# A change to a kernel

A Trainium2 kernel in Tile for eight cores. Each change is traced through the code before it is run; then its result is given, and at the end why.

## The inputs

From the reference program:

~~~python
D_MODEL = 1024
BATCH = 1
SEQ = 512
DEPTH = 2
GRID_W = 64
CTX_LEN = 256
N_MIXERS = 2
N_A = (DEPTH + 1) // 2
N_B = DEPTH // 2
MLA_HEADS = 8
QK_NOPE = 128
QK_ROPE = 64
V_DIM = 128
QK_DIM = QK_NOPE + QK_ROPE
Q_LORA = 384
KV_LORA = 256
ROPE_THETA = 10000.0
Q_BLOCK = 128
GM_CHUNK = 128
GM_GROUPS = 8
GM_HALF = 2 * D_MODEL
GM_GROUP_DIM = GM_HALF // GM_GROUPS
FFN_HIDDEN = 4 * D_MODEL
N_MOD = 6
EPS = 1e-6
kernel_name = "hybrid_mla_gmlp_prefix_dit"
_drawn_inputs = setup_float32
def setup_float32(seed: int = 0) -> dict:
    key = jax.random.key(0)
    ks = jax.random.split(key, 32)
    D = D_MODEL
    def nrm(k, shape, scale):
        return jax.random.normal(k, shape, jnp.float32) * scale
    def gain(k, shape):
        return 1.0 + 0.05 * jax.random.normal(k, shape, jnp.float32)
    return {
        "x": nrm(ks[0], (BATCH, SEQ, D), 1.0),
        "c": nrm(ks[1], (BATCH, D), 1.0),
        "ctx": nrm(ks[2], (BATCH, CTX_LEN, D), 1.0),
        "c_ctx": nrm(ks[3], (D,), 1.0),
        "ada_w": nrm(ks[4], (DEPTH, D, N_MOD * D), 0.5 * D ** -0.5),
        "ada_b": nrm(ks[5], (DEPTH, N_MOD * D), 0.01),
        "norm_mix_g": gain(ks[6], (DEPTH, D)),
        "norm_ffn_g": gain(ks[7], (DEPTH, D)),
        "mla_wq_a": nrm(ks[8], (N_A, D, Q_LORA), D ** -0.5),
        "mla_q_a_norm": gain(ks[9], (N_A, Q_LORA)),
        "mla_wq_b": nrm(ks[10], (N_A, Q_LORA, MLA_HEADS * QK_DIM), Q_LORA ** -0.5),
        "mla_wkv_a": nrm(ks[11], (N_A, D, KV_LORA + QK_ROPE), D ** -0.5),
        "mla_kv_a_norm": gain(ks[12], (N_A, KV_LORA)),
        "mla_wkv_b": nrm(ks[13], (N_A, KV_LORA, MLA_HEADS * (QK_NOPE + V_DIM)), KV_LORA ** -0.5),
        "mla_q_norm": gain(ks[14], (N_A, QK_DIM)),
        "mla_k_norm": gain(ks[15], (N_A, QK_DIM)),
        "mla_wo": nrm(ks[16], (N_A, MLA_HEADS * V_DIM, D), (MLA_HEADS * V_DIM) ** -0.5),
        "gm_w_in": nrm(ks[17], (N_B, D, 2 * GM_HALF), D ** -0.5),
        "gm_ln_g": gain(ks[18], (N_B, GM_HALF)),
        "gm_ln_b": nrm(ks[19], (N_B, GM_HALF), 0.02),
        "gm_ws": nrm(ks[20], (N_B, GM_GROUPS, GM_CHUNK, GM_CHUNK), GM_CHUNK ** -0.5),
        "gm_bs": gain(ks[21], (N_B, GM_GROUPS, GM_CHUNK)),
        "gm_w_out": nrm(ks[22], (N_B, GM_HALF, D), GM_HALF ** -0.5),
        "ffn_w1": nrm(ks[23], (DEPTH, D, FFN_HIDDEN), D ** -0.5),
        "ffn_w2": nrm(ks[24], (DEPTH, FFN_HIDDEN, D), FFN_HIDDEN ** -0.5),
    }
def setup_float32(seed=0):
    import zlib
    import numpy as np
    out = dict(_drawn_inputs(seed))
    spreads = {}
    factors = {'ctx': 5.172,
     'norm_mix_g': 3.273,
     'mla_q_a_norm': 8.0,
     'mla_kv_a_norm': 8.0,
     'mla_q_norm': 8.0,
     'mla_k_norm': 8.0,
     'gm_ln_g': 5.787,
     'gm_ln_b': 25.782,
     'gm_bs': 5.685,
     'norm_ffn_g': 4.388}
    for name, (base, spread) in spreads.items():
        noise = np.random.default_rng([zlib.crc32(name.encode()), seed]).standard_normal(out[name].shape)
        drawn = base * np.exp(spread * noise) if base else spread * noise
        out[name] = __import__('jax').numpy.asarray(drawn.astype(out[name].dtype))
    for name, factor in factors.items():
        out[name] = (out[name] * factor).astype(out[name].dtype)
    return out
def setup_inputs():
    return {k: jnp.asarray(v).astype(jnp.bfloat16) for k, v in setup_float32(0).items()}
~~~

## The kernel

This version passes the check below. Parts that the changes do not touch are left out, as marked.

~~~python
from contextlib import ExitStack
import numpy as np
import concourse.bass as bass
from concourse import mybir
BF = mybir.dt.bfloat16
F16 = mybir.dt.float16
F32 = mybir.dt.float32
I32 = mybir.dt.int32
AF = mybir.ActivationFunctionType
OP = mybir.AluOpType
AX = mybir.AxisListType
EPS = 1e-6
QSC = 1.0 / 16.0
def input_shard_spec():
    a = ("core_a", "core_b", "hbm")
    return {
        "ctx": (None, a, None),
        "c": (None, a),
        "c_ctx": (a,),
        "ada_w": (None, a, None),
        "ffn_w1": (None, None, a),
        "ffn_w2": (None, a, None),
# ... lines 23 to 30 left out
def _rope_table():
    tok = np.arange(512)
    row, col = (tok // 64).astype(np.float32), (tok % 64).astype(np.float32)
    inv = (np.float32(10000.0) ** (-np.arange(0, 32, 2, dtype=np.float32) / 32)).astype(np.float32)
    ar, ac = row[:, None] * inv[None], col[:, None] * inv[None]
    ang = np.concatenate([ar, ar, ac, ac], axis=-1)
    return np.concatenate([np.cos(ang).T, np.sin(ang).T], axis=0).astype(np.float32)
def _const_table():
    import ml_dtypes
    out = np.zeros((128, 384), np.float32)
    out[:, 0:128] = np.eye(128)
    e = np.eye(64)
    out[:, 128:256] = np.block([[e, e], [e, e]])
    p = np.zeros((64, 64))
    for j in range(64):
        p[j ^ 16, j] = 1
    out[0:64, 256:384] = np.concatenate([e, p], axis=1)
    return out.astype(ml_dtypes.bfloat16)
def kernel(tc, ins, outs):
    nc = tc.nc
    V, A, G, PE, SY = nc.vector, nc.scalar, nc.gpsimd, nc.tensor, nc.sync
    rope_d = nc.inline_tensor(_rope_table(), name="rope_tab")
    const_d = nc.inline_tensor(_const_table(), name="const_tab")
    ET = mybir.EngineType
    def dep(inst, on, why):
        tc.add_manual_dep(inst.ins, on.ins.name,
                          mybir.DependencyInfo(mybir.DependencyClass.Sync, mybir.DependencyReason.DATA), reason=why)
    with tc.sbuf_pool(name="wts", bufs=1) as wp, tc.sbuf_pool(name="work", bufs=2) as wk, \
            ExitStack() as phase:
        ps = phase.enter_context(tc.psum_pool(name="ps", bufs=4))
        mp = phase.enter_context(tc.sbuf_pool(name="mla", bufs=1))
        def T(shape, dt, name):
            return wp.tile(shape, dt, name=name)
        def M(shape, dt, name, bufs=1):
            return mp.tile(shape, dt, name=name, bufs=bufs)
        def W(shape, dt, name):
            return wk.tile(shape, dt, name=name)
        def bank(name="bk"):
            return ps.tile([128, 512], F32, name=name, tag="bank", bufs=4)
        def dbank(name="db"):
            return ps.tile([128, 1024], F32, name=name, tag="dbank", bufs=2)
# ... lines 72 to 77 left out
        pesr = T([128, 8, 96], BF, "pesr")
        qr = T([128, 8, 3, 64], F16, "qr")
        orr = [T([128, 8, 32], F16, f"orr{s}") for s in range(2)]
        hr = [[[T([128, 8, 32, 4], F16, f"hr{i}{s}{h}") for h in range(2)] for s in range(2)] for i in range(2)]
        pr = [[[T([128, 8, 4, 32], BF, f"pr{i}{s}{h}") for h in range(2)] for s in range(2)] for i in range(2)]
        pieces = ((0, 2), (2, 2), (4, 2), (6, 1), (7, 1))
        prq = [T([128, 8, n, 32], BF, f"prq{q}") for q, (_, n) in enumerate(pieces)]
        lnr = [T([128, 8, 4], F32, f"lnr{s}") for s in range(2)]
        wo = T([128, 8, 1024], BF, "wo")
        f0 = T([128, 8, 1024], BF, "f0")
        outr = [wo, f0]
        shared = [m1r, m2r, m3r, m4r, kvr, kpr, pesr, qr, *orr, wo, f0, *lnr, *prq]
        for grp in (hr, pr):
            for i in range(2):
                for s in range(2):
                    shared += grp[i][s]
        ada1 = M([128, 2048], BF, "ada1")
        ada2 = M([128, 4096], BF, "ada2")
# ... lines 96 to 105 left out
        tabo = M([128, 96], F32, "tabo")
        def kp(ap):
            return ap.rearrange("(k p) f -> p k f", p=128)
        def col(ap):
            return ap.rearrange("(p o) -> p o", o=1)
        V.memset(pesr[:], 0.0)
        with tc.collective(replica_groups=[list(range(8))], shared_outs=[t[:] for t in shared], sems=47) as cc, \
                tc.manual_schedule(engines={ET.PE, ET.Pool, ET.DVE, ET.Activation, ET.SP}):
            sem_i = [0]
            def bcast(out, in_, repeat=None, rearrange=None):
                s = cc.sems[sem_i[0]]
                sem_i[0] += 1
                kw = dict(repeat=repeat) if repeat else dict(rearrange=rearrange)
                inc = cc.remote_dma_broadcast_einops(out, in_, remote_sem=s, **kw)
                cc.wait_inc(s, inc, acquire=[out])
            def load(out, in_, gate=None):
                i = SY.dma_start(out=out, in_=in_)
                if gate is not None:
                    dep(i, gate, "load gate")
                return i
            A.dma_start(out=ccol[:, 0:1], in_=col(ins["c"][0]))
            A.dma_start(out=ada1[:, 1024:2048], in_=ins["ada_w"][0, :, 1024:2048])
            A.preload_act_table_set("natural_log_exp_and_others")
            A.dma_start(out=cst[:], in_=const_d[:])
            A.dma_start(out=brow[:], in_=ins["ada_b"][:].rearrange("l (k p) -> (l k) p", p=128))
            SY.dma_start(out=ada1[:, 0:1024], in_=ins["ada_w"][0, :, 0:1024])
            pid = SY.partition_id()
            SY.dma_start(out=xs[0:64, :],
# ... lines 134 to 167 left out
            def rstd_act(out, ms, scale):
                A.activation(out, ms, AF.Ln, bias=epsc[:], scale=scale)
                A.activation(out, out, AF.Exp, scale=-0.5)
            def warm(pool, n, w=512):
                p = pool()
                for _ in range(n):
                    PE.matmul(p[:, 0:w], lhsT=onb[:], rhs=one5[:, 0:w], start=True, stop=True)
# ... lines 175 to 188 left out
            pv = ps.tile([128, 1024], BF, name="pv", tag="bank", bufs=4)
# ... lines 190 to 202 left out
            px = ps.tile([128, 8, 96], BF, name="px", tag="bank", bufs=4)
# ... lines 204 to 217 left out
            pv = ps.tile([128, 1024], BF, name="pv", tag="bank", bufs=4)
            warm(bank, 3, 256)
            PE.transpose(pv[:, 0:37], rows[:], idb[0:37, 0:37])
            pv2 = ps.tile([128, 1024], BF, name="pv2", tag="bank", bufs=4)
# ... lines 222 to 230 left out
            warm(bank, 4, 256)
            def rot_cols(eng, t, base, lo, hi):
                src = t[:, lo:hi, base:base + 64].rearrange("p k (g h i) -> p k g h i", g=2, h=2)
                dst = t[:, lo:hi, base + 64:base + 128].rearrange("p k (g h i) -> p k g h i", g=2, h=2)
                eng.tensor_scalar(dst[:, :, :, 0, :], src[:, :, :, 1, :], -1.0, None, OP.mult)
                eng.tensor_copy(dst[:, :, :, 1, :], src[:, :, :, 0, :])
# ... lines 237 to 286 left out
            def qproj(t):
                for k in range(8):
                    PE.matmul(pq[:, 64 * t:64 * t + 64], lhsT=wa[:, k, 128 * t:128 * t + 128],
                              rhs=hT[:, k, 0:64], start=(k == 0), stop=(k == 7))
# ... lines 291 to 329 left out
            class Modulation:
                def __init__(self, w, nb, recv, lo, name, alloc):
                    self.w, self.nb, self.recv, self.lo, self.name = w, nb, recv, lo, name
                    self.p = alloc()
                def mms(self, lo, hi):
                    for j in range(lo, hi):
                        PE.matmul(self.p[:, j:j + 1], lhsT=self.w[:, 128 * j:128 * j + 128], rhs=cT[:, 0:1],
                                  start=True, stop=True)
                def send(self):
                    nb, lo = self.nb, self.lo
                    sm = T([128, nb], F32, self.name + "s")
                    V.scalar_tensor_tensor(sm[:], bcol[:, lo:lo + nb], 0.125, self.p[:, 0:nb], OP.mult, OP.add)
                    bcast(self.recv[:], sm[:], repeat="R p f -> S p R f")
            def modsum(nb, recv, name):
                m = T([128, nb], F32, name)
                V.tensor_reduce(out=m[:], in_=recv[:].rearrange("p r f -> p f r"), axis=AX.X, op=OP.add)
                return m
# ... lines 347 to 349 left out
            def ffn_views(t, l):
                w1, w2 = kp(ins["ffn_w1"][l]), kp(ins["ffn_w2"][l])
                tv = t[:, 0:4, :].rearrange("p a b -> p (a b)").rearrange("p (k f) -> p k f", k=8)
                return tv, t[:, 4:8, :], w1, w2
            w10, w20, w1d, w2d = ffn_views(f0, 0)
            def load_w10(j, gate=None):
                load(w10[:, 2 * j:2 * j + 2, :], w1d[:, 2 * j:2 * j + 2, :], gate)
# ... lines 357 to 365 left out
            def load_ada3(j, gate=None):
                load(ada3[:, 1024 * j:1024 * j + 1024], ins["ada_w"][1, :, 1024 * j:1024 * j + 1024], gate)
            def ktok(b, g):
                return kpr[:, :, 32 * g:32 * g + 32] if b == 2 else kvr[:, :, b, 32 * g:32 * g + 32]
# ... lines 370 to 389 left out
            def qmm(s, h):
                for b in range(3):
                    PE.matmul(pq_[s][:, 256 * h:256 * h + 256], lhsT=wqb[:, b, 128 * h:128 * h + 128],
                              rhs=qr[:, :, b, 32 * s:32 * s + 32], start=(b == 0), stop=(b == 2))
# ... lines 394 to 396 left out
            def kstat(g):
                o = slice(256 * g, 256 * g + 256)
                p = pks[:, o] if g < 2 else pk2[:, 0:256]
                PE.matmul(p, lhsT=onb[:], rhs=sqk[:, o], start=True, stop=False)
                PE.matmul(p, lhsT=e0[:], rhs=pesr[:, :, 32 * g:32 * g + 32], start=False, stop=True)
# ... lines 402 to 414 left out
            def qnope(s):
                o = slice(256 * s, 256 * s + 256)
                V.tensor_copy(qn[:, o], pq_[s][:, 0:256])
                G.tensor_tensor(sqn[:, o], qn[:, o], qn[:, o], OP.mult)
            def qrope(s):
                o = slice(256 * s, 256 * s + 256)
                V.tensor_tensor(qp[:, o], pq_[s][:, 256:512], tabq[:, o], OP.mult)
                A.activation(sqp[:, o], pq_[s][0:64, 256:512], AF.Square)
# ... lines 423 to 430 left out
            def scores(t):
                S = dbank()
                for g in range(3):
                    PE.matmul(S[:, 256 * g:256 * g + 256], lhsT=qn[:, 128 * t:128 * t + 128],
                              rhs=kn[:, 256 * g:256 * g + 256], start=True, stop=False)
                    PE.matmul(S[:, 256 * g:256 * g + 256], lhsT=qp[:, 128 * t:128 * t + 128], rhs=ktok(2, g),
                              start=False, stop=True)
                Ss[t] = S
            def top(t):
                Sp = mp.tile([128, 768], F32, name="Sp", bufs=2)
                mx = wk.tile([128, 1], F32, name="mx")
                V.tensor_tensor_reduce(out=Sp[:], in0=Ss[t][:, 0:768], in1=rk[:], scale=1.0, scalar=-3.0e38,
                                       op0=OP.mult, op1=OP.max, accum_out=mx[:])
                nmx = wk.tile([128, 1], F32, name="nmx")
                V.tensor_scalar(nmx[:], mx[:], srq[t // 2][:, t % 2:t % 2 + 1], -1.0, OP.mult, OP.mult)
                Sps[t], nms[t] = Sp, nmx
            def expo(t):
                P = mp.tile([128, 768], F16, name="P", bufs=3)
                sm = M([128, 1], F32, f"sm{t}")
                A.activation(P[:], Sps[t][:], AF.Exp, bias=nms[t][:], scale=srq[t // 2][:, t % 2:t % 2 + 1], accum_out=sm[:])
                Ps[t] = (P, sm)
            def normp(t):
                sm = Ps[t][1]
                V.reciprocal(sm[:], sm[:])
                dgs[t] = M([128, 128], F16, f"dgs{t}")
                if t == 3:
                    A.activation(dgs[t][:], idf[:], AF.Copy, scale=sm[:])
                else:
                    G.tensor_scalar(dgs[t][:], idf[:], sm[:], None, OP.mult)
            def flip(t, pp):
                s, u = divmod(t, 2)
                if u == 0:
                    PTs[s] = mp.tile([128, 6, 256], F16, name="PT", bufs=2)
                for b in range(6):
                    PE.transpose(pp[:, b, :], Ps[t][0][:, 128 * b:128 * b + 128], idf[:])
                return pp
            def values(s):
                po = bank()
                for b in (4, 5, 0, 1, 2, 3):
                    PE.matmul(po[:, 0:256], lhsT=vv[:, b, :], rhs=PTs[s][:, b, :], start=(b == 4), stop=(b == 3))
                return po
            rss = {}
            def scaled(s):
                pb = bank()
                for u in range(2):
                    PE.matmul(pb[:, 128 * u:128 * u + 128], lhsT=onh1[:], rhs=dgs[2 * s + u][:], start=True, stop=True)
                rs = W([128, 256], F32, "rs")
                A.copy(rs[:], pb[:, 0:256])
                rss[s] = rs
            def normed(s, po):
                i = V.tensor_tensor(osb[:, 256 * s:256 * s + 256], po[:, 0:256], rss[s][:], OP.mult)
                bcast(orr[s][:], osb[:, 256 * s:256 * s + 256].rearrange("p (r t) -> p r t", r=8),
                      rearrange="R p S f -> S p R f")
                return i
            pqs = [bank(), bank()]
            srq = [M([128, 2], F32, f"srq{s}") for s in range(2)]
            def qstat(s):
                for t in range(2):
                    o = slice(256 * s + 128 * t, 256 * s + 128 * t + 128)
                    PE.matmul(pqs[s][:, t:t + 1], lhsT=sqn[:, o], rhs=onb[:, 0:1], start=True, stop=False)
                    PE.matmul(pqs[s][:, t:t + 1], lhsT=sqp[:, o], rhs=onb[0:64, 0:1], start=False, stop=True)
                A.activation(srq[s][:], pqs[s][:, 0:2], AF.Ln, bias=epsc[:], scale=1.0 / 192)
                A.activation(srq[s][:], srq[s][:], AF.Exp, bias=lnqs[:], scale=-0.5)
# ... lines 494 to 505 left out
            def vmm(js):
                for j in js:
                    g, h = divmod(j, 2)
                    for b in range(2):
                        PE.matmul(pvs[j // 4][:, 128 * (j % 4):128 * (j % 4) + 128],
                                  lhsT=ckc[:, b, g, 128 * h:128 * h + 128],
                                  rhs=wkvb[:, b, 128:256], start=(b == 0), stop=(b == 1))
# ... lines 513 to 517 left out
            def pbank():
                return ps.tile([128, 6, 128], F16, name="pp", tag="bank", bufs=4)[:]
# ... lines 520 to 533 left out
            pt = ps.tile([128, 2048], F16, name="db", tag="dbank", bufs=2)
# ... lines 535 to 553 left out
            def project1(u, pw, bs):
                for b in bs:
                    for h in range(8):
                        PE.matmul(pw[:, 32 * b:32 * b + 32], lhsT=wo[:, h, 512 * u + 128 * b:512 * u + 128 * b + 128],
                                  rhs=orr[1][:, h, :], start=(h == 0), stop=(h == 7))
            def gated1(u, pw):
                o = slice(4 * u, 4 * u + 4)
                x1t = W([128, 128], F32, "red")[:].rearrange("p (a b) -> p a b", a=4)
                V.tensor_tensor(x1t, pw[:, 0:128].rearrange("p (a b) -> p a b", a=4),
                                m2[:, o].unsqueeze(2).broadcast_to([128, 4, 32]), OP.mult)
                V.tensor_tensor(x1[1][:, o, :], x1t, xT[:, o, 32:64], OP.add)
            def project(s):
                for b in range(8):
                    pw = bank()
                    for h in range(8):
                        PE.matmul(pw[:, 0:32], lhsT=wo[:, h, 128 * b:128 * b + 128], rhs=orr[s][:, h, :],
                                  start=(h == 0), stop=(h == 7))
                    V.scalar_tensor_tensor(x1[s][:, b, :], pw[:, 0:32], m2[:, b:b + 1],
                                           xT[:, b, 32 * s:32 * s + 32], OP.mult, OP.add)
            project(0)
            class Norm:
                def __init__(self, s, x, gain, shift, dst, *pb):
                    self.pb = pb
                    self.s, self.x, self.gain, self.shift, self.dst = s, x, gain, shift, dst
                    self.sq = W([128, 8, 32], BF, "sq")
                def square(self, h):
                    A.activation(self.sq[:, 4 * h:4 * h + 4, :], self.x[:, 4 * h:4 * h + 4, :], AF.Square)
                def xgain(self):
                    self.xg = W([128, 8, 32], F32, "xg")
                    G.tensor_tensor(self.xg[:], self.x[:], self.gain.unsqueeze(2).broadcast_to([128, 8, 32]), OP.mult)
                def rstd_a(self):
                    pn = bk[0](*self.pb)
                    for k in range(8):
                        PE.matmul(pn[:, 0:32], lhsT=onb[:], rhs=self.sq[:, k, :], start=(k == 0), stop=(k == 7))
                    r = W([128, 32], F32, "nr")
                    rstd_act(r[:], pn[:, 0:32], 1.0 / 1024)
                    self.r = r[:]
                def rstd_p1(self):
                    self.pn = pn = bk[0](*self.pb)
                    for k in range(8):
                        PE.matmul(pn[0:32, 0:1], lhsT=self.sq[:, k, :], rhs=onb[:, 0:1], start=(k == 0), stop=(k == 7))
                def rstd_p1b(self):
                    ms = W([32, 1], F32, "ms")
                    V.tensor_scalar(ms[:], self.pn[0:32, 0:1], 1.0 / 1024, EPS, OP.mult, OP.add)
                    rt = W([32, 1], F32, "rt")
                    G.tensor_tensor(rt[:], ms[:], half[0:32, 0:1], OP.pow)
                    self.rt = rt
                def diag(self):
                    self.dg = W([32, 32], F16, "dg")
                    V.tensor_scalar(self.dg[:], idf[0:32, 0:32], self.rt[:], None, OP.mult)
                def rstd_p2(self):
                    PE.matmul(self.pn[:, 64:96], lhsT=onh, rhs=self.dg[:], start=True, stop=True)
                    self.r = self.pn[:, 64:96]
                def send(self, h):
                    lo, n = [(0, 4), (4, 4)][h] if len(self.dst) == 2 else [(0, 2), (2, 2), (4, 4)][h]
                    o = slice(lo, lo + n)
                    xn = W([128, 4, 32], F32, "xn")[:, 0:n, :]
                    V.tensor_tensor(xn, self.xg[:, o, :], self.r.unsqueeze(1).broadcast_to([128, n, 32]), OP.mult)
                    hs = W([128, 32, n], F16, f"hs{lo}{n}")
                    i = V.tensor_tensor(hs[:].rearrange("p t k -> p k t"), xn,
                                        self.shift[:, o].unsqueeze(2).broadcast_to([128, n, 32]), OP.add)
                    bcast(self.dst[h][:].rearrange("p r t k -> p r (t k)"), hs[:].rearrange("p t k -> p (t k)"),
                          repeat="R p f -> S p R f")
                    return i
            def start_norm(n):
                n.square(0)
                n.square(1)
                n.xgain()
            def reduce_v(dst, x, recv, h):
                t = W([128, 128], F32, "red")
                V.tensor_reduce(out=t[:], in_=recv[h][:].rearrange("p r a b -> p (a b) r"), axis=AX.X, op=OP.add)
                V.tensor_tensor(dst[:, 4 * h:4 * h + 4, :].rearrange("p a b -> p (a b)"), t[:],
                                x[:, 4 * h:4 * h + 4, :].rearrange("p a b -> p (a b)"), OP.add)
            def mids(n, x, recv):
                def first():
                    reduce_v(n.x, x, recv, 0)
                    n.square(0)
                def second():
                    reduce_v(n.x, x, recv, 1)
                def third():
                    n.square(1)
                    n.xgain()
                return first, second, third
# ... lines 637 to 658 left out
            nB = Norm(1, x1[1], gf[0][:], shf0, hr[0][1], 0)
            start_norm(nB)
            phase.close()
            pp2 = phase.enter_context(tc.psum_pool(name="ps2", bufs=8, reuse_waits="tile"))
            def bank2(i):
                return pp2.tile([128, 512], F32, name=f"k{i}", tag=f"k{i}", bufs=1)
            bk[0] = bank2
            for i in range(8):
                bank2(i)
            lp = phase.enter_context(tc.sbuf_pool(name="late", bufs=1, reuse_waits="tile"))
            def L(shape, dt, name, bufs=1):
                return lp.tile(shape, dt, name=name, bufs=bufs)
            ada4 = L([128, 3072], BF, "ada4")
            win = L([128, 8, 512], BF, "win")
            wout = L([128, 2, 1024], BF, "wout")
            f1 = L([128, 8, 1024], BF, "f1")
            w11, w21, w1e, w2e = ffn_views(f1, 1)
            def hview(h, k):
                t, j = (h[k // 4], k % 4) if len(h) == 2 else (h[min(k // 2, 2)], k % 4 if k > 3 else k % 2)
                return t[:, :, :, j].rearrange("p r t -> p (r t)")
            class Out:
                def __init__(self, w, src, nk, gate, dst):
                    self.w, self.src, self.nk, self.gate, self.dst = w, src, nk, gate, dst
                def piece(self, q, banks):
                    b0, nb = pieces[q]
                    part = W([128, 8, nb, 32], BF, f"pq{q}")
                    ps_ = [bank2(i) for i in banks]
                    if len(ps_) > nb:
                        for hf in range(2):
                            for k in range(self.nk):
                                PE.matmul(ps_[hf][:, 0:128], lhsT=self.w[:, k, 128 * b0:128 * b0 + 128],
                                          rhs=self.src[:, k, 128 * hf:128 * hf + 128], start=(k == 0),
                                          stop=(k == self.nk - 1))
                        jobs = [(0, slice(0, 4), ps_[0][:, 0:128]), (0, slice(4, 8), ps_[1][:, 0:128])]
                    else:
                        for k0 in range(0, self.nk, 2):
                            for bb in range(nb):
                                b = b0 + bb
                                for k in range(k0, k0 + 2):
                                    PE.matmul(ps_[bb][:, 0:256], lhsT=self.w[:, k, 128 * b:128 * b + 128],
                                              rhs=self.src[:, k, :], start=(k == 0), stop=(k == self.nk - 1))
                        jobs = [(bb, slice(0, 8), ps_[bb][:, 0:256]) for bb in range(nb)]
                    for n, (bb, rs, i) in enumerate(jobs):
                        b = b0 + bb
                        o = part[:, rs, bb, :]
                        i = i.rearrange("p (r t) -> p r t", t=32)
                        if n == 0:
                            first = A.activation(o, i, AF.Copy, scale=self.gate[:, b:b + 1])
                        else:
                            V.tensor_scalar(o, i, self.gate[:, b:b + 1], None, OP.mult)
                    bcast(self.dst[q][:].rearrange("p r a b -> p r (a b)"), part[:].rearrange("p r a b -> p r (a b)"),
                          rearrange="R p S f -> S p R f")
                    return first
                def mms(self, ps_, h, bbs, ks):
                    for k in ks:
                        for bb in bbs:
                            b = 4 * h + bb
                            PE.matmul(ps_[bb][:, 0:256], lhsT=self.w[:, k, 128 * b:128 * b + 128],
                                      rhs=self.src[:, k, :], start=(k == 0), stop=(k == self.nk - 1))
                def evac(self, ps_, h):
                    part = W([128, 8, 4, 32], BF, f"part{h}")
                    for bb in range(4):
                        b = 4 * h + bb
                        o = part[:, :, bb, :]
                        i = ps_[bb][:, 0:256].rearrange("p (r t) -> p r t", r=8)
                        if bb % 2 == 0:
                            A.activation(o, i, AF.Copy, scale=self.gate[:, b:b + 1])
                        else:
                            last = V.tensor_scalar(o, i, self.gate[:, b:b + 1], None, OP.mult)
                    bcast(self.dst[h][:].rearrange("p r a b -> p r (a b)"), part[:].rearrange("p r a b -> p r (a b)"),
                          rearrange="R p S f -> S p R f")
                    return last
                def half(self, h, banks, hook=None):
                    ps_ = [bank2(i) for i in banks]
                    self.mms(ps_, h, range(4), [0, 1])
                    if self.nk == 4:
                        if hook is not None:
                            hook()
                        for bb in range(4):
                            self.mms(ps_, h, [bb], [2, 3])
                    return self.evac(ps_, h)
                def both(self, banks0, banks1):
                    p0, p1 = [bank2(i) for i in banks0], [bank2(i) for i in banks1[:2]]
                    self.mms(p0, 0, range(4), [0])
                    self.mms(p1, 1, range(2), [0])
                    self.mms(p0, 0, range(4), [1])
                    self.evac(p0, 0)
                    p1 += [bank2(i) for i in banks1[2:]]
                    self.mms(p1, 1, range(2, 4), [0])
                    self.mms(p1, 1, range(4), [1])
                    self.evac(p1, 1)
            def reduce_add(dst, x, recv, h, pb):
                p = bank2(pb)
                for r in range(8):
                    PE.matmul(p[:, 0:128], lhsT=idb, rhs=recv[h][:, r, :, :].rearrange("p a b -> p (a b)"),
                              start=(r == 0), stop=(r == 7))
                V.tensor_tensor(dst[:, 4 * h:4 * h + 4, :].rearrange("p a b -> p (a b)"), p[:, 0:128],
                                x[:, 4 * h:4 * h + 4, :].rearrange("p a b -> p (a b)"), OP.add)
            def ffn_in(w1, h, banks, mid=None, early=None):
                hid = W([128, 4, 256], BF, "hid")
                p = [bank2(i) for i in banks]
                def mms(m, kh, ks=None):
                    for k in ks or range(4 * kh, 4 * kh + 4):
                        PE.matmul(p[m][:, 0:256], lhsT=w1[:, k, 128 * m:128 * m + 128], rhs=hview(h, k),
                                  start=(k == 0), stop=(k == 7))
                def evac(m):
                    rl = wk.tile([128, 256], F16, name=f"rl{m % 2}", bufs=1)
                    A.activation(rl[:], p[m][:, 0:256], AF.Relu)
                    if m < 2:
                        A.activation(hid[:, m, :], rl[:], AF.Square)
                    else:
                        V.tensor_tensor(hid[:, m, :], rl[:], rl[:], OP.mult)
                if mid is not None:
                    mid[0]()
                for ks in [range(4)] if len(h) == 2 else [range(2), range(2, 4)]:
                    for m in range(4):
                        mms(m, 0, ks)
                if early is not None:
                    early()
                for m in range(2):
                    mms(m, 1)
                evac(0)
                if mid is not None:
                    mid[1]()
                evac(1)
                mms(2, 1)
                evac(2)
                mms(3, 1)
                evac(3)
                if mid is not None:
                    mid[2]()
                return hid
            x2 = [T([128, 8, 32], F32, f"x2{s}") for s in range(2)]
            x3 = [T([128, 8, 32], F32, f"x3{s}") for s in range(2)]
            gin = kp(ins["gm_w_in"][0, :, bass.ds(pid * 256, 256)])
            gin2 = kp(ins["gm_w_in"][0, :, bass.ds(pid * 256 + 2048, 256)])
            gates = []
            def send_b():
                nB.rstd_a()
                nB.send(0)
                gates.append(nB.send(1))
            hidA = ffn_in(w10, hA0, (4, 5, 6, 7), early=send_b)
            g = gates[0]
            load(wsr[:], ins["gm_ws"][0, 0], gate=g)
            load(bst[1:2, :], ins["gm_bs"][0])
            load(lbt[0:1, :], ins["gm_ln_b"][:])
            load(lng[:], ins["gm_ln_g"][:].broadcast_to([128, 256]))
            load(win[:, :, 256:512], gin2)
            m3 = modsum(24, m3r, "m3")
            gm = T([128, 8], F32, "gmg")
            V.scalar_tensor_tensor(gm[:], m3[:, 8:16], 1.0, mixg[1], OP.add, OP.mult)
            outA = Out(w20, hidA, 4, gff0, pr[0][0])
            load(win[:, :, 0:256], gin, gate=outA.half(0, (1, 2, 3, 0)))
            g = outA.half(1, (4, 5, 6, 7))
            for j in range(3):
                load(ada4[:, 1024 * j:1024 * j + 1024], ins["ada_w"][1, :, 3072 + 1024 * j:4096 + 1024 * j],
                     gate=g if j == 0 else None)
            load(wout[:], kp(ins["gm_w_out"][0]))
            def load_f1(j, g):
                for i in (2 * j, 2 * j + 1):
                    if i < 4:
                        load(w11[:, 2 * i:2 * i + 2, :], w1e[:, 2 * i:2 * i + 2, :], gate=g)
                    else:
                        load(w21[:, i - 4:i - 3, :], w2e[:, i - 4:i - 3, :], gate=g)
            nA = Norm(0, x2[0], gm[:], m3[:, 0:8], hr[1][0], 0)
            hidB = ffn_in(w10, hr[0][1], (0, 1, 2, 3), mids(nA, x1[0], pr[0][0]))
            wsT = T([128, 128], F16, "wsT")
            brr = T([128, 128], F16, "brr")
            bll = T([128, 256], F16, "bll")
            outB = Out(w20, hidB, 4, gff0, pr[0][1])
            def send_norm(n):
                n.rstd_a()
                n.send(0)
                n.send(1)
            def norm_and_spatial():
                send_norm(nA)
                pws = pp2.tile([128, 1024], BF, name="k1", tag="k1", bufs=1)
                PE.transpose(pws[:, 0:128], wsr[:], idb)
                A.copy(wsT[:], pws[:, 0:128])
            load_f1(0, outB.half(0, (4, 5, 6, 7), norm_and_spatial))
            V.memset(brr[:], 0.0)
            V.memset(bll[:], 0.0)
# ... lines 841 to 850 left out
                def __init__(self, s, pv, pu, px):
                    self.pvb, self.pub, self.pxb = pv, pu, px
                    self.s, self.h = s, hr[1][s]
                    self.uu = L([128, 512], BF, "uu", 2)
                def u(self, c, ks=range(8)):
                    if c == 0:
                        self.pu = bank2(self.pub)
                    o = slice(256 * c, 256 * c + 256)
                    for k in ks:
                        PE.matmul(self.pu[:, o], lhsT=win[:, k, 128 * c:128 * c + 128],
                                  rhs=hview(self.h, k), start=(k == 0), stop=(k == 7))
                    if ks[-1] == 7:
                        A.activation(self.uu[:, o], self.pu[:, o], AF.Gelu)
# ... lines 864 to 881 left out
                def bias(self):
                    self.pmx = [bank2(i) for i in self.pxb]
                    for c in range(2):
                        for n in range(2):
                            PE.matmul(self.pmx[c][:, 128 * n:128 * n + 128],
                                      lhsT=bll[:, 128 * c:128 * c + 128], rhs=brr[:],
                                      start=(n == 0), stop=False)
# ... lines 889 to 910 left out
                def mix(self, c):
                    if c == 0:
                        self.pd = L([128, 2, 256], BF, "prod", 2)
                    for n in range(2):
                        o = self.pmx[c][:, 128 * n:128 * n + 128]
                        for v in [self.vn] if n == 0 else [self.vg, self.vn]:
                            PE.matmul(o, lhsT=v[:, n, 128 * c:128 * c + 128], rhs=self.ws[:, n, :], start=False,
                                      stop=(n == 1 and v is self.vn))
                    V.tensor_tensor(self.pd[:, c, :], self.pmx[c][:, 0:256],
                                    self.uu[:, 256 * c:256 * c + 256], OP.mult)
# ... lines 921 to 942 left out
            nB.send(1)
            outA = Out(wout, ga.pd, 2, gg, pr[1][0])
            outA.half(0, (4, 5, 6, 7))
            load_f1(3, outA.half(1, (1, 2, 3, 0)))
            m4 = modsum(24, m4r, "m4")
            V.scalar_tensor_tensor(gf[1][:], m4[:, 8:16], 1.0, ffng[1], OP.add, OP.mult)
            gb.v(halves)
            reduce_add(x3[0], x2[0], pr[1][0], 0, 5)
            reduce_add(x3[0], x2[0], pr[1][0], 1, 7)
            nA = Norm(0, x3[0], gf[1][:], m4[:, 0:8], hr[0][0], 1)
            start_norm(nA)
            gb.u(0)
# ... lines 955 to 963 left out
            nA.send(1)
            outB = Out(wout, gb.pd, 2, gg, pr[1][1])
            outB.both((4, 5, 6, 7), (2, 0, 3, 1))
            A.preload_act_table_set("natural_log_exp_and_others")
            gff1 = m4[:, 16:24]
            nB = Norm(1, x3[1], gf[1][:], m4[:, 0:8], hr[0][1], 4)
            hidA = ffn_in(w11, hr[0][0], (4, 5, 6, 7), mids(nB, x2[1], pr[1][1]))
            outA = Out(w21, hidA, 4, gff1, pr[0][0])
            outA.half(0, (0, 1, 2, 3), lambda: send_norm(nB))
            outA.half(1, (5, 6, 7, 4))
            def store(s, lo, hi, gate=None):
                i = SY.dma_start(out=outs[0][0, 256 * s:256 * s + 256, lo:hi].rearrange("(r p) f -> p r f", p=32),
                                 in_=outr[s][0:32, :, lo:hi])
                if gate is not None:
                    dep(i, gate, "store gate")
            def tokens(s, xf, lo, n, eng, pb):
                pf = pp2.tile([32, n, 128], BF, name=f"k{pb}", tag=f"k{pb}", bufs=1)
                for b in range(n):
                    PE.transpose(pf[:, b, :], xf[:, lo + b, :], idb)
                of = wk.tile([32, 128 * n], BF, name=f"of{n}{lo}", bufs=1)
                i = eng(of[:], pf[:].rearrange("p a b -> p (a b)"))
                bcast(outr[s][0:32, :, 128 * lo:128 * lo + 128 * n], of[:], repeat="R p f -> S p R f")
                return i
            xf = [T([128, 8, 32], BF, f"xf{s}") for s in range(2)]
            hidB = ffn_in(w11, hr[0][1], (0, 1, 2, 3), [lambda: reduce_v(xf[0], x3[0], pr[0][0], 0),
                                          lambda: reduce_v(xf[0], x3[0], pr[0][0], 1), lambda: None])
            outB = Out(w21, hidB, 4, gff1, prq)
            tokens(0, xf[0], 0, 4, A.copy, 4)
            store(0, 0, 512)
            tokens(0, xf[0], 4, 4, V.tensor_copy, 5)
            outB.piece(0, (6, 7))
            outB.piece(1, (0, 1))
            outB.piece(2, (2, 3))
            store(0, 512, 768, outB.piece(3, (4,)))
            outB.piece(4, (5, 1))
            def last_reduce(q):
                b0, nb = pieces[q]
                p = bank2((6, 7, 0, 4, 6)[q])
                for r in range(8):
                    PE.matmul(p[:, 0:32 * nb], lhsT=idb, rhs=prq[q][:, r, :, :].rearrange("p a b -> p (a b)"),
                              start=(r == 0), stop=(r == 7))
                o = xf[1][:, b0:b0 + nb, :].rearrange("p a b -> p (a b)")
                V.tensor_tensor(o, p[:, 0:32 * nb], x3[1][:, b0:b0 + nb, :].rearrange("p a b -> p (a b)"), OP.add)
            def last_tokens(q):
                return tokens(1, xf[1], pieces[q][0], pieces[q][1], A.copy, (2, 3, 7, 5, 2)[q])
            last_reduce(0)
            last_reduce(1)
            g = last_tokens(0)
            store(0, 768, 1024, g)
            last_tokens(1)
            last_reduce(2)
            last_reduce(3)
            last_reduce(4)
            last_tokens(2)
            g = last_tokens(3)
            store(1, 0, 256, g)
            store(1, 256, 512)
            last_tokens(4)
            store(1, 512, 768)
            store(1, 768, 1024)
~~~

## The check

Each version is built for the chip and then run in the instruction-level simulator with its race detector on. The run must end, and the outputs must be finite and agree with the reference within bounds. A version can fail by a data race, a semaphore race, a deadlock, NaN or inf, wrong values, a read of memory that it has not written, or a refusal by the build. The simulator fills memory that was never written with NaN and refuses most reads of bytes that still belong to an earlier tile. Tile gives a tile its slot at its first write; tiles of one tag take their slots in the order in which the code first writes them, while other ready work may be reordered; a deadlock over slots is found when the kernel is built.

## Change 1, to the kernel above

~~~diff
--- before.py
+++ after.py
@@ -81,7 +81,7 @@
         hr = [[[T([128, 8, 32, 4], F16, f"hr{i}{s}{h}") for h in range(2)] for s in range(2)] for i in range(2)]
         pr = [[[T([128, 8, 4, 32], BF, f"pr{i}{s}{h}") for h in range(2)] for s in range(2)] for i in range(2)]
         pieces = ((0, 2), (2, 2), (4, 2), (6, 1), (7, 1))
-        prq = [T([128, 8, n, 32], BF, f"prq{q}") for q, (_, n) in enumerate(pieces)]
+        prq = [T([128, 8, n, 32] if q < 2 else [128, 2, 128 * n], BF, f"prq{q}") for q, (_, n) in enumerate(pieces)]
         lnr = [T([128, 8, 4], F32, f"lnr{s}") for s in range(2)]
         wo = T([128, 8, 1024], BF, "wo")
         f0 = T([128, 8, 1024], BF, "f0")
@@ -109,15 +109,20 @@
         def col(ap):
             return ap.rearrange("(p o) -> p o", o=1)
         V.memset(pesr[:], 0.0)
-        with tc.collective(replica_groups=[list(range(8))], shared_outs=[t[:] for t in shared], sems=47) as cc, \
+        with tc.collective(replica_groups=[list(range(8))], shared_outs=[t[:] for t in shared], sems=46) as cc, \
                 tc.manual_schedule(engines={ET.PE, ET.Pool, ET.DVE, ET.Activation, ET.SP}):
             sem_i = [0]
-            def bcast(out, in_, repeat=None, rearrange=None):
-                s = cc.sems[sem_i[0]]
-                sem_i[0] += 1
+            def bcast(out, in_, repeat=None, rearrange=None, before=None, wait=True):
+                if before is None:
+                    s, n, outs_ = cc.sems[sem_i[0]], 0, []
+                    sem_i[0] += 1
+                else:
+                    s, n, outs_ = before
                 kw = dict(repeat=repeat) if repeat else dict(rearrange=rearrange)
                 inc = cc.remote_dma_broadcast_einops(out, in_, remote_sem=s, **kw)
-                cc.wait_inc(s, inc, acquire=[out])
+                if not wait:
+                    return s, n + inc, outs_ + [out]
+                cc.wait_inc(s, n + inc, acquire=outs_ + [out])
             def load(out, in_, gate=None):
                 i = SY.dma_start(out=out, in_=in_)
                 if gate is not None:
@@ -709,6 +714,24 @@
                     bcast(self.dst[q][:].rearrange("p r a b -> p r (a b)"), part[:].rearrange("p r a b -> p r (a b)"),
                           rearrange="R p S f -> S p R f")
                     return first
+                def piece_by_tokens(self, q, w, banks):
+                    b0, nb = pieces[q]
+                    n = 128 * nb
+                    part = W([128, 2, n], BF, f"pq{q}")
+                    ps_ = [bank2(i) for i in banks]
+                    src = self.src[:].rearrange("p k (r a t) -> p k a r t", r=8, a=2)
+                    for a in range(2):
+                        o = ps_[a][:, 0:n] if len(ps_) > 1 else ps_[0][:, n * a:n * a + n]
+                        for k in range(self.nk):
+                            PE.matmul(o, lhsT=src[:, k, a], rhs=w[:, k, 128 * (b0 - 4):128 * (b0 - 4) + n],
+                                      start=(k == 0), stop=(k == self.nk - 1))
+                    if len(ps_) > 1:
+                        i = A.copy(part[:, 0, :], ps_[0][:, 0:n])
+                        V.tensor_copy(part[:, 1, :], ps_[1][:, 0:n])
+                    else:
+                        i = A.copy(part[:].rearrange("p a f -> p (a f)"), ps_[0][:, 0:2 * n])
+                    bcast(self.dst[q][:], part[:], rearrange="R (S t) a f -> S (R t) a f")
+                    return i
                 def mms(self, ps_, h, bbs, ks):
                     for k in ks:
                         for bb in bbs:
@@ -810,8 +833,8 @@
             outA = Out(w20, hidA, 4, gff0, pr[0][0])
             load(win[:, :, 0:256], gin, gate=outA.half(0, (1, 2, 3, 0)))
             g = outA.half(1, (4, 5, 6, 7))
-            for j in range(3):
-                load(ada4[:, 1024 * j:1024 * j + 1024], ins["ada_w"][1, :, 3072 + 1024 * j:4096 + 1024 * j],
+            for j in range(2):
+                load(ada4[:, 1536 * j:1536 * j + 1536], ins["ada_w"][1, :, 3072 + 1536 * j:4608 + 1536 * j],
                      gate=g if j == 0 else None)
             load(wout[:], kp(ins["gm_w_out"][0]))
             def load_f1(j, g):
@@ -967,10 +990,31 @@
             A.preload_act_table_set("natural_log_exp_and_others")
             gff1 = m4[:, 16:24]
             nB = Norm(1, x3[1], gf[1][:], m4[:, 0:8], hr[0][1], 4)
-            hidA = ffn_in(w11, hr[0][0], (4, 5, 6, 7), mids(nB, x2[1], pr[1][1]))
+            gdg = L([128, 4, 128], BF, "gdg")
+            grow = L([128, 512], BF, "grow")
+            w2g = L([128, 4, 512], BF, "w2g")
+            for b in range(4):
+                G.tensor_scalar(gdg[:, b, :], idb, gff1[:, 4 + b:5 + b], None, OP.mult)
+            sel = L([128, 2, 32], BF, "sel")
+            G.memset(sel[:], 0.0)
+            def gate_rows():
+                p = bank2(3)
+                PE.matmul(p[:], lhsT=onb[:], rhs=gdg[:].rearrange("p b f -> p (b f)"), start=True, stop=True)
+                A.copy(grow[:], p[:])
+            m_ = mids(nB, x2[1], pr[1][1])
+            hidA = ffn_in(w11, hr[0][0], (4, 5, 6, 7), (m_[0], lambda: (m_[1](), gate_rows()), m_[2]))
             outA = Out(w21, hidA, 4, gff1, pr[0][0])
             outA.half(0, (0, 1, 2, 3), lambda: send_norm(nB))
             outA.half(1, (5, 6, 7, 4))
+            for k in range(4):
+                G.tensor_tensor(w2g[:, k, :], w21[:, k, 512:1024], grow[:], OP.mult)
+            xhi, xlo = L([128, 4, 32], BF, "xhi"), L([128, 4, 32], BF, "xlo")
+            G.tensor_copy(xhi[:], x3[1][:, 4:8, :])
+            G.tensor_tensor(xlo[:], x3[1][:, 4:8, :], xhi[:], OP.subtract)
+            s16 = L([128, 16], F32, "s16")
+            V.tensor_reduce(out=s16[:], in_=idb.rearrange("p (r t) -> p t r", r=8), axis=AX.X, op=OP.add)
+            for a in range(2):
+                V.tensor_copy(sel[:, a, 16 * a:16 * a + 16], s16[:])
             def store(s, lo, hi, gate=None):
                 i = SY.dma_start(out=outs[0][0, 256 * s:256 * s + 256, lo:hi].rearrange("(r p) f -> p r f", p=32),
                                  in_=outr[s][0:32, :, lo:hi])
@@ -993,31 +1037,44 @@
             tokens(0, xf[0], 4, 4, V.tensor_copy, 5)
             outB.piece(0, (6, 7))
             outB.piece(1, (0, 1))
-            outB.piece(2, (2, 3))
-            store(0, 512, 768, outB.piece(3, (4,)))
-            outB.piece(4, (5, 1))
+            outB.piece_by_tokens(2, w2g, (2, 3))
+            store(0, 512, 768, outB.piece_by_tokens(3, w2g, (4,)))
+            outB.piece_by_tokens(4, w2g, (5, 1))
             def last_reduce(q):
                 b0, nb = pieces[q]
-                p = bank2((6, 7, 0, 4, 6)[q])
+                p = bank2((6, 7)[q])
                 for r in range(8):
                     PE.matmul(p[:, 0:32 * nb], lhsT=idb, rhs=prq[q][:, r, :, :].rearrange("p a b -> p (a b)"),
                               start=(r == 0), stop=(r == 7))
                 o = xf[1][:, b0:b0 + nb, :].rearrange("p a b -> p (a b)")
                 V.tensor_tensor(o, p[:, 0:32 * nb], x3[1][:, b0:b0 + nb, :].rearrange("p a b -> p (a b)"), OP.add)
             def last_tokens(q):
-                return tokens(1, xf[1], pieces[q][0], pieces[q][1], A.copy, (2, 3, 7, 5, 2)[q])
+                return tokens(1, xf[1], pieces[q][0], pieces[q][1], A.copy, (2, 3)[q])
+            def final_start(q, b):
+                p, (b0, nb) = bank2(b), pieces[q]
+                for j in range(nb):
+                    for x in (xhi, xlo):
+                        PE.matmul(p[0:32, 128 * j:128 * j + 128], lhsT=x[:, b0 - 4 + j, :], rhs=idb,
+                                  start=(j == 0 and x is xhi), stop=False)
+                return p
+            def final(q, p, eng, **kw):
+                b0, nb = pieces[q]
+                n = 128 * nb
+                for a in range(2):
+                    PE.matmul(p[0:32, 0:n], lhsT=sel[:, a, :], rhs=prq[q][:, a, :], start=False, stop=(a == 1))
+                of = wk.tile([32, n], BF, name=f"off{q}", bufs=1)
+                i = eng(of[:], p[0:32, 0:n])
+                return i, bcast(outr[1][0:32, :, 128 * b0:128 * b0 + n], of[:], repeat="R p f -> S p R f", **kw)
             last_reduce(0)
             last_reduce(1)
             g = last_tokens(0)
             store(0, 768, 1024, g)
             last_tokens(1)
-            last_reduce(2)
-            last_reduce(3)
-            last_reduce(4)
-            last_tokens(2)
-            g = last_tokens(3)
+            p2, p3, p4 = final_start(2, 0), final_start(3, 4), final_start(4, 5)
+            final(2, p2, A.copy)
+            g, half_sent = final(3, p3, V.tensor_copy, wait=False)
             store(1, 0, 256, g)
             store(1, 256, 512)
-            last_tokens(4)
+            final(4, p4, A.copy, before=half_sent)
             store(1, 512, 768)
             store(1, 768, 1024)
~~~

### Trace

1. Hunks in order.
 - `prq[2..4]` become `[128, 2, 128*n]`.
 - `sems=47` becomes 46, and `bcast` gains `before` and `wait`.
 - `piece_by_tokens` is new, under tag `pq{q}`, on the banks it is handed.
 - `ada4` loads in two pieces instead of three.
 - New late tiles are `gdg`, `grow`, `w2g`, `sel`, `xhi`, `xlo` and `s16`. `gate_rows` uses bank 3.
 - The tail: pieces 2, 3 and 4 go by tokens. `final_start` takes banks 0, 4 and 5, and `final` uses tags `off{q}`. Finals 3 and 4 share one semaphore.

2. `prq` sizes. For n=2, 8·2·32 = 512 elements and 2·256 = 512. For n=1, 256 and 256. `part` under `pq{q}` keeps its size likewise. `last_reduce` indexes `prq[q][:, r, :, :]` only for q=0,1, which keep four dimensions.

3. Semaphore count. Before, `tokens(1, ...)` took five semaphores. Now there are two tokens, final 2, and one for finals 3 and 4 together, which makes four. The five pieces are unchanged, so 47 − 1 = 46 and `cc.sems[sem_i[0]]` ends at index 45.

4. Can the shared semaphore be met early? Final 3 calls `bcast(..., wait=False)`, which sends on s and returns `(s, inc3, [out3])`. Final 4 sends on the same s and calls `cc.wait_inc(s, n + inc, acquire=outs_ + [out])`, with n = inc3. The Trainium skill's DMA page warns about a wait at an intermediate value when two DMAs share a semaphore. Here no intermediate wait exists: the only target is the full sum, which needs every increment of both sends.
 The region of final 3 is columns 768:896 and that of final 4 is 896:1024. The stores between them read 0:256 and 256:512. `store(1, 512, 768)` uses final 2's own wait, and `store(1, 768, 1024)` comes after the joint wait. No store reads unacquired columns.

5. `ada4`: j=0 fills 0:1536 from 3072:4608, and j=1 fills 1536:3072 from 4608:6144. This is the same coverage as three pieces of 1024.

6. Gate row. `gdg[:, b, :]` is the identity times `gff1[:, 4+b]`, a diagonal, on Pool from SBUF operands. `onb` serves as ones (the sums elsewhere are scaled by 1/1024 and 1/192), so `p[:, 128*b+f]` = gate of feature 128(4+b)+f, in one full bank of 512 fp32. `A.copy(grow[:], p[:])` moves it to SBUF before Pool reads it, so Pool never touches PSUM.
 Bank 3 was last used by `outB.both`, where `p1[2]` is evacuated by ACT. Its next tile is in `outA.half(0, (0, 1, 2, 3))`, first written after `ffn_in`. The PE order is both, gate_rows, half. PE waits on Pool's four `tensor_scalar`, which need only `m4`, already reduced. No instruction waits on a later one here.

7. `w2g[:, k, :]` takes `w21[:, k, 512:1024]`, so piece column 128·(b0−4) is 0, 256 and 384 for q=2,3,4, with widths 256, 128 and 128. The end is 512, the tile's width.

8. `piece_by_tokens`, q=2. `src` views 256 tokens as (r 8, a 2, t 16). `src[:, k, a]` is 8 runs of 16, 128 weight columns, and output row r·16+t is token a·16+t of core r. Every later dimension stays within the partition. Groups a=0 and a=1 sit in banks 2 and 3.
 For q=3 both groups share bank 4, at columns 0:128 and 128:256. Does the second `start` damage the first? Group a=0 runs k=0..3 to its stop before a=1 starts. The PSUM page says `first_mm` clears bits and not data, and nothing is added to a=0 afterwards. `A.copy` then reads 256 written columns.
 For q=4, banks 5 and 1 take one group each. ACT and DVE read different banks.

9. The exchange `"R (S t) a f -> S (R t) a f"`. Source partition S·16+t goes to core S, which matches r = S. It lands at partition R·16+t, so eight senders fill all 128 partitions of `prq[q]`. No byte stays NaN. Whether the builder's einops form accepts a partition split is not on the printed lines.

10. `sel`. `s16[p, t]` sums `idb[p, 16r+t]` over r, which is 1 where p mod 16 = t. Pool zeroes all of `sel`. DVE then writes columns 0:16 of a=0 and 16:32 of a=1, a write-after-write that Tile tracks. The matmul with `sel[:, a, :]` gives row 16a+t' = the sum over R of `prq[16R+t', a, f]`, and zeros in the other half. Rows match the token index of `xhi`.

11. Bits in `final_start` for q=2. The order is j=0 xhi with start, j=0 xlo adding, j=1 xhi without start, j=1 xlo adding. Does j=1 add onto stale data? The first matmul clears the whole bank in quadrant 0 and sets bits only on columns 0:128. Columns 128:256 are clear, so xhi overwrites and xlo adds. `final` then adds over 0:256 with a=0 and a=1, all bits set. For q=3 and 4 there is one j, starting with start. Reads cover `p[0:32, 0:n]`, exactly the written part.

12. Values of x. `xhi` and `xlo` come from `x3[1][:, 4:8, :]`, written by `m_[1]`'s `reduce_v` on half 1 inside `ffn_in`, earlier in the code. `lhsT=x[:, b0-4+j, :]`, `rhs=idb` gives the transpose, features 128(b0+j). The hi and lo parts restore x to about 16 bits. Rounding the gate and `w2g` to bf16 adds error of the size the bf16 partials already carry, so wrong values are not indicated.

13. Banks and slots in the tail. Bank 0 previously held piece 1, bank 4 piece 3, and bank 5 piece 4. All are evacuated by ACT or DVE without waiting on the finals. Tokens 0 and 1 use banks 2 and 3 after piece 2, and the reduces use 6 and 7. PE then runs three starts, final 2, final 3 and final 4. Each final waits on its arrivals, which depend only on pieces already issued on every core. No cycle appears.

14. Overwriting `f0` through `outr[1]`. A peer sends final q only after receiving piece q from every core, and each core computes those pieces after its layer-0 use of `w10` and `w20`. So the remote write has an ordered predecessor.

15. Unwritten data. `xf[1][:, 4:8, :]` is no longer written, and `tokens(1, ...)` reads only blocks 0:4. The `off{q}` tags replace `of24`, `of16` and `of17` at equal size. The late pool grows about 7 KiB. Its total cannot be formed with the pool lines left out.

16. Weighing. No fault was found. The riskiest new access is the unwaited write of final 3 into `outr[1]`, closed by `cc.wait_inc(s, n + inc, acquire=outs_ + [out])` ahead of `store(1, 768, 1024)`. Residual risk lies in the builder's handling of the partition split and of the three-dimensional weights. The forecast is a pass.

Verdict before the run: it passes the check (chance of passing: 83 in 100).

### Result

The version was refused by the build.

~~~text
AssertionError: matmul: the stationary operand (lhsT) lowers to [[1024, 128], [32, 8], [1, 16]], which must be a [K, M] pattern with exactly one free dimension (got 3 dims including the partition dim); slice or rearrange lhsT so its free dims merge (the compiler back end: "RHS AP can only have one free dimension")
~~~

## Trying a fix

The message rejects a stationary operand of partition step 1024, then [32, 8] and [1, 16]. In `piece_by_tokens`, `self.src` is `hid`, 4·256 = 1024 elements per partition. The added view `"p k (r a t) -> p k a r t"` with r=8, a=2 leaves t=16, so `src[:, k, a]` is 8 runs of 16, 32 apart. They cannot merge, since 16 times step 1 is not 32. A repair needs 128 columns on one step, still 16 tokens per core. Splitting tokens by parity gives that: column 32r + 2t + a is 2(16r + t) + a, so the pattern is [2, 128]. Row 16r + t keeps its core and the exchange stays. `sel` must then send row t of half a to output row 2t + a. The other printed `lhsT` operands of the change have one free dimension.

~~~diff
--- before.py
+++ after.py
@@ -720,5 +720,5 @@
                     part = W([128, 2, n], BF, f"pq{q}")
                     ps_ = [bank2(i) for i in banks]
-                    src = self.src[:].rearrange("p k (r a t) -> p k a r t", r=8, a=2)
+                    src = self.src[:].rearrange("p k (m a) -> p k a m", a=2)
                     for a in range(2):
                         o = ps_[a][:, 0:n] if len(ps_) > 1 else ps_[0][:, n * a:n * a + n]
@@ -1015,5 +1015,5 @@
             V.tensor_reduce(out=s16[:], in_=idb.rearrange("p (r t) -> p t r", r=8), axis=AX.X, op=OP.add)
             for a in range(2):
-                V.tensor_copy(sel[:, a, 16 * a:16 * a + 16], s16[:])
+                V.tensor_copy(sel[:].rearrange("p a (t b) -> p a b t", b=2)[:, a, a, :], s16[:])
             def store(s, lo, hi, gate=None):
                 i = SY.dma_start(out=outs[0][0, 256 * s:256 * s + 256, lo:hi].rearrange("(r p) f -> p r f", p=32),
~~~

Each weight operand now lowers to one free dimension, [2, 128]. For either a, `sel` has a one at column 2t + a where the partition is t modulo 16, so the two matmuls fill all 32 rows in the order that `xhi`, `xlo` and the stores use. No size, bank or semaphore changes. The build stopped before the exchange that splits the partitions between S and t, which may still be refused, and the late pool's total is unproved; these keep the forecast moderate. Chance of passing: 66 in 100.

The patched version passed the check.

The pass confirms that a stationary operand of one free dimension with step 2 is accepted, and that outputs stay within bounds with tokens split by parity and `sel` changed to match; the patched version was not run on a chip. The patch cures the fault and keeps what the change set out to do: it rewrites two of the change's lines and adds no order. The two edits were only run together. The exchange and the late pool's total, both left open in the forecast, passed too.

## Why change 1 failed

The rule that decides the case is the message's: a stationary operand is `[K, M]` with exactly one free dimension. Before the change, the `piece` calls that the change replaced kept to it: the weight slice `self.w[:, k, 128 * b:128 * b + 128]` (with `b0` for `b` in piece 4) was the stationary operand and the tokens were `rhs`. `piece_by_tokens` swaps the two roles, so the token view becomes the operand under the rule.

On a chip. The build refuses this version, so no program exists and nothing reaches a chip.

The trace in hindsight. Step 8 went wrong. It looked straight at `src[:, k, a]`, described it as "8 runs of 16", and closed the operand with "Every later dimension stays within the partition". That tests the partition rule only; whether a stationary operand may have two free dimensions was assumed. The printed stationary operands in the passing code, such as `wa[:, k, 128 * t:128 * t + 128]` and `self.sq[:, k, :]`, come down to a single free run. That contrast gave suspicion; the message gives the rule itself.

Step 16 named "three-dimensional weights" as a residual risk yet left it unresolved. Step 9's doubt about the partition split was no fault: the patched version keeps that `bcast` and passes.

To carry over. When a change makes a sliced or rearranged view the `lhsT` of a matmul, write out its step and count pairs and check that everything after the partition merges into one free dimension; staying inside the partition is not enough.
